# A change to a kernel

A Trainium2 kernel in raw Bass. Each change is traced through the code before it is run; then its result is given, and at the end why.

## The inputs

From the reference program:

~~~python
D_MODEL = 1024
BATCH = 1
SEQ = 512
DEPTH = 1
PLE_DIM = 256
MIX_WIDTH = D_MODEL
ATTN_WIDTH = MIX_WIDTH // 2
SGU_WIDTH = MIX_WIDTH - ATTN_WIDTH
HEAD_DIM = 64
N_ATTN_HEADS = ATTN_WIDTH // HEAD_DIM
N_SGU_GROUPS = 4
SGU_GROUP_DIM = SGU_WIDTH // N_SGU_GROUPS
SGU_CHUNK = 128
DILATION_PAIRS = ((128, 1), (512, 4), (2048, 16))
QBLK = 128
D_FF = ((8 * D_MODEL + 3 * 256 - 1) // (3 * 256)) * 256
PROJ_COLS = 3 * ATTN_WIDTH + 2 * SGU_WIDTH
EPS = 1e-6
NEG = -1e30
DEPTH_2 = 2
N_MIXERS = 2
N_A_LAYERS = (DEPTH_2 + 1) // 2
N_B_LAYERS = DEPTH_2 // 2
Q_BLOCK = 128
SB_HEADS = 16
SB_HEAD_DIM = D_MODEL // SB_HEADS
DSA_HEADS = 16
DSA_LATENT = 128
DSA_V_DIM = D_MODEL // DSA_HEADS
IDX_HEADS = 8
IDX_DIM = 64
TOPK_MAX = 256
DSA_IN = DSA_HEADS * DSA_LATENT + DSA_LATENT + IDX_HEADS * IDX_DIM + IDX_DIM + IDX_HEADS
NUM_BUCKETS = 32
MAX_DISTANCE = 128
FFN_DIM = 2816
CONV_W = 3
RMS_EPS = 1e-6
NEG_2 = -1e30
_drawn_inputs = setup_inputs
def setup_inputs(seed=0):
    out = dict(first_inputs(seed))
    for name, value in second_inputs(seed + 1).items():
        if name != "x":
            out[name + "_2"] = value
    return out
def setup_inputs(seed=0):
    import zlib
    import numpy as np
    out = dict(_drawn_inputs(seed))
    spreads = {}
    factors = {'sgu_ln_g': 3.478,
     'sgu_ln_b': 6.822,
     'b_pe_gate': 8.0,
     'ada_b_2': 6.372,
     'norm_mix_2': 6.356,
     'norm_ffn_2': 4.896,
     'dsa_q_norm_2': 8.0,
     'dsa_k_norm_2': 8.0,
     'rel_bias_2': 5.067,
     'ffn_conv_b_2': 8.0}
    for name, (base, spread) in spreads.items():
        noise = np.random.default_rng([zlib.crc32(name.encode()), seed]).standard_normal(out[name].shape)
        drawn = base * np.exp(spread * noise) if base else spread * noise
        out[name] = __import__('jax').numpy.asarray(drawn.astype(out[name].dtype))
    for name, factor in factors.items():
        out[name] = (out[name] * factor).astype(out[name].dtype)
    return out
~~~

## The kernel

This version passes the check below. Parts that the changes do not touch are left out, as marked.

~~~python
from contextlib import ExitStack
import math
import numpy as np
import concourse.bass as bass
from concourse import mybir
F32 = mybir.dt.float32
F32R = mybir.dt.float32r
BF16 = mybir.dt.bfloat16
U32 = mybir.dt.uint32
ACT = mybir.ActivationFunctionType
ALU = mybir.AluOpType
P = 128
S = 512
D = 1024
DC = D // P
TT = S // P
# ... lines 17 to 23 left out
D_HEADS, D_LAT, D_V = 16, 128, 64
IDX_HEADS, IDX_DIM = 8, 64
TOPK = 128
BUCKETS, MAX_DIST = 32, 128
EPS = 1e-6
NEG = -1e30
TAKEN = -3e38
BLOCK = D
RAW = 4
SPLIT = 4
X_PARTS = 4
MOD = 6 * DC
SPAN = 640
# ... lines 37 to 39 left out
AHEAD = 2
# ... lines 41 to 44 left out
START, _n = {}, 0
for _name, _count in PHASES:
    START[_name] = _n
# ... lines 48 to 71 left out
NORM_GROUPS = {"pre_mix": (8,), "sgu": (4,), "attn": (3, 1), "post_mix": (7, 1), "pre_ffn": (2, 2, 2, 1, 1),
               "post_ffn": (2, 2, 2, 1, 1), "mix0": (7, 1), "ffn0": (7, 1), "mix1": (2, 2, 2, 1, 1), "ffn1": (7, 1)}
NORM_INDEX = {name: n for n, name in enumerate(NORM_GROUPS)}
# ... lines 75 to 80 left out
    before = 0
# ... lines 82 to 91 left out
for _name, _count in VECS:
    VEC[_name] = _n
# ... lines 94 to 100 stand in the diff
        return (stack or ctx).enter_context(nc.sbuf_tensor(name, shape, dt))
    def sem(name):
        return ctx.enter_context(nc.semaphore(name))
    with ctx:
        x = sb("x", [P, DC, S])
        a_hi = sb("a_hi", [P, DC, S], F32R)
        a_lo = sb("a_lo", [P, DC, S], F32R)
        raw = sb("raw", [P, RAW, BLOCK])
        w_hi = sb("w_hi", [P, SPLIT, BLOCK], F32R)
        w_lo = sb("w_lo", [P, SPLIT, BLOCK], F32R)
        big = sb("big", [P, 24, S])
        tmp = sb("tmp", [P, 4, S])
        y = sb("y", [P, DC, S])
        bias = sb("bias", [P, DC, S])
        squares = sb("squares", [P, 2, S])
        square_sum = sb("square_sum", [P, 2, S])
        rms = sb("rms", [P, 5, TT])
# ... lines 118 to 127 left out
        n_stat = 2 * D_HEADS * TT
        neg_max = sb("neg_max", [P, n_stat])
        den = sb("den", [P, n_stat])
        rden = sb("rden", [P, n_stat])
# ... lines 132 to 140 stand in the diff
            sgu_g = sb("sgu_g", [P, P], F32, first)
            sgu_b = sb("sgu_b", [P, P], F32, first)
            bs = sb("bs", [P, GROUPS, P], F32, first)
            ws = sb("ws", [P, GROUPS, P], F32, first)
        with ExitStack() as second:
            probs_t = sb("probs_t", [P, 4, S], F32, second)
# ... lines 147 to 149 left out
        with ExitStack() as second:
            k_lat = sb("k_lat", [P, S], F32, second)
            not_selected = sb("not_selected", [P, TT, S], BF16, second)
            lat_hi = sb("lat_hi", [P, S], F32R, second)
            lat_lo = sb("lat_lo", [P, S], F32R, second)
            ctx.push(second.pop_all())
        bank = [ctx.enter_context(nc.psum_tensor(f"bank{i}", [P, S], F32)) for i in range(8)]
        rstd_bank = bank[5]
        ident = consts[:, 0, :]
        ones = consts[:, 1, :]
# ... lines 160 to 164 left out
        q_rms = squares[:, 0, 0:5 * D_HEADS * TT].rearrange("p (k n) -> p k n", k=5)
# ... lines 166 to 169 left out
        def f32(ap):
            return ap.bitcast(F32)
# ... lines 172 to 174 left out
        high_ready = sem("high_ready")
        split_ready = sem("split_ready")
        block_done = sem("block_done")
        banks_free = {"act": sem("banks_free_act"), "dve": sem("banks_free_dve")}
        down_done = sem("down_done")
# ... lines 180 to 186 stand in the diff
        rms_ready, inverse_step, rstd_ready = sem("rms_ready"), sem("inverse_step"), sem("rstd_ready")
        scaled_ready, hi_ready, lo_ready, lo_pool_ready = sem("scaled_ready"), sem("hi_ready"), sem("lo_ready"), sem("lo_pool_ready")
        x_ready = sem("x_ready")
        z_step, z_std, z_normed = sem("z_step"), sem("z_std"), sem("z_normed")
        ws_masked = sem("ws_masked")
        mixed_ready, mixed_step, sgu_ready = sem("mixed_ready"), sem("mixed_step"), sem("sgu_ready")
        post_step = sem("post_step")
        silu_ready, conv_base, conv_step, hidden_ready = sem("silu_ready"), sem("conv_base"), sem("conv_step"), sem("hidden_ready")
        cond_ready, ada_done, ada_copied, mods_ready = sem("cond_ready"), sem("ada_done"), sem("ada_copied"), sem("mods_ready")
        ada_landed = [sem(f"ada_landed{j}") for j in range(4)]
        pe_ready, gate_ready, gate_step = sem("pe_ready"), sem("gate_ready"), sem("gate_step")
# ... lines 198 to 206 stand in the diff
            eng, before = FREED[name]
            if eng == "x":
                return x_ready, X_AT[name] + n
            return banks_free[eng], 4 + before[eng] + n
        def low_done(name, c):
            if name not in POOL_LOWS:
                return lo_ready, LOW_AT[name] + c + 1
            return (lo_pool_ready, POOL_AT[name] + c // 2 + 1) if c % 2 else (lo_ready, LOW_AT[name] + c // 2 + 1)
        def pe_begin(pe, name):
            before = FREED[name][1]
            pe.wait_ge(banks_free["act"], 4 + before["act"])
            pe.wait_ge(banks_free["dve"], 4 + before["dve"])
        def pe_three_passes(pe, o, lhs_hi, lhs_lo, rhs_hi, rhs_lo, start, stop, **kw):
            pe.matmul(o, lhs_hi, rhs_hi, start=start, stop=False, **kw)
            pe.matmul(o, lhs_hi, rhs_lo, start=False, stop=False, **kw)
            return pe.matmul(o, lhs_lo, rhs_hi, start=False, stop=stop, **kw)
        def pe_tile(pe, name, j, i, first_bank=0, norm=None):
            s = (START[name] + j) % SPLIT
            pe.wait_ge(split_ready, START[name] + 1 + i)
            counter, value = freed(name, i - 3)
            pe.wait_ge(counter, value)
            for k in range(DC):
                if norm and k == DC - 2:
                    pe_sum_group(pe, norm, 0)
                m = pe_three_passes(pe, bank[(j + first_bank) % 4][:], w_hi[:, s, k * P:(k + 1) * P], w_lo[:, s, k * P:(k + 1) * P],
                                    a_hi[:, k, :], a_lo[:, k, :], k == 0, k == DC - 1)
            m.then_inc(block_done, 1)
        def pe_tile_pair(pe, name, j, chunks, high, low, start=True, stop=True):
# ... lines 235 to 315 left out
        def pe_down(pe, name, n, norm=None):
            def chunk(j, i, start=False):
# ... lines 318 to 321 left out
                for c in (4, 5, 6, 7, 0, 1, 2, 3) if start else range(DC):
                    if start and c == 0:
                        pe_begin(pe, {"down1": "pe_proj", "down2": "qi", "down3": "end"}[name])
                    m = pe_three_passes(pe, bank[c][:], w_hi[:, s, c * P:(c + 1) * P], w_lo[:, s, c * P:(c + 1) * P],
                                        hi, lo, start, False, skip_group_check=True)
# ... lines 327 to 348 left out
        def attention(name, heads):
            sems = {k: sem(f"{name}_{k}") for k in
                    ("scores", "scaled", "masked", "exp", "rden", "normed", "turned", "copied", "out", "evac")}
            units = [(2 * pair + side, i) for pair in range(heads // 2) for i in range(TT) for side in range(2)]
# ... lines 353 to 372 stand in the diff
                    u = step - 3
                    h, i = units[u]
                    pe.wait_ge(sems["normed"], u + 1)
                    if u >= 2:
                        pe.wait_ge(sems["copied"], u - 1)
                    for j in range(i + 1):
                        m = pe.transpose(bank[(3, 5)[u % 2]][:, j * P:(j + 1) * P], tmp[:, u % 4, j * P:(j + 1) * P], ident)
                    m.then_inc(sems["turned"], 1)
                if step >= 4 and step % 2:
                    u = step - 4
                    h, i = units[u]
                    pe.wait_ge(sems["copied"], u + 1)
                    if h >= 4 and i == 0:
                        pe.wait_ge(*evacuated(h // 2 - 2))
                    for j in range(i + 1):
                        for side in range(2):
                            o = out_bank(h)[64 * side:64 * side + 64, i * P:(i + 1) * P]
                            m = pe.matmul(o, values(h - 1 + side, j), probs(u - 1 + side)[:, j * P:(j + 1) * P], start=j == 0, stop=j == i)
                            if j == i:
                                m.then_inc(sems["out"], 1)
        def dve_attention(v, sems, units, tables, base, low=None, scaled=False):
            for step in range(len(units) + 5):
                if low is not None and step >= 5 and units[step - 5][0] % 2 and units[step - 5][1] == TT - 1:
                    low(v, units[step - 5][0] // 2)
                if step < len(units):
                    u = step
                    h, i = units[u]
                    cols = P * (i + 1)
                    v.wait_ge(sems["scaled" if scaled else "scores"], u + 1)
# ... lines 402 to 404 left out
                                           -1.0, 3e38, ALU.add, ALU.min, neg_max[:, base + u:base + u + 1]).then_inc(sems["masked"], 1)
# ... lines 406 to 414 left out
        def act_attention(a, sems, units, probs, base, evacuate, scale=None):
            late = scale is not None
            for step in range(len(units) + 3 + late):
                if late and step < len(units):
                    u = step
                    h, i = units[u]
                    cols = P * (i + 1)
                    a.wait_ge(sems["scores"], u + 1)
                    if u >= 4:
                        a.wait_ge(sems["turned"], u - 3)
                    a.activation(tmp[:, u % 4, 0:cols], bank[u % 3][:, 0:cols], ACT.Copy, scale=scale(h, i)).then_inc(sems["scaled"], 1)
                if late <= step < len(units) + late:
                    u = step - late
                    h, i = units[u]
                    cols = P * (i + 1)
                    a.wait_ge(sems["masked"], u + 1)
                    a.activation(tmp[:, u % 4, 0:cols], tmp[:, u % 4, 0:cols], ACT.Exp, bias=neg_max[:, base + u:base + u + 1],
                                 scale=-1.0, accum_out=den[:, base + u:base + u + 1]).then_inc(sems["exp"], 1)
                if 1 + late <= step <= len(units) + late:
                    u = step - 1 - late
                    h, i = units[u]
                    cols = P * (i + 1)
                    a.wait_ge(sems["turned"], u + 1)
                    if u >= 4:
                        a.wait_ge(sems["out"], u - 3)
                    a.activation(probs(u)[:, 0:cols], bank[(3, 5)[u % 2]][:, 0:cols], ACT.Copy).then_inc(sems["copied"], 1)
                if step >= 3 + late:
                    u = step - 3 - late
                    h, i = units[u]
                    if h % 2 and i == TT - 1:
                        a.wait_ge(sems["out"], u + 1)
                        evacuate(a, h // 2)
# ... lines 447 to 458 left out
        def b_slice(flat, slots, h, n, cols=None, at=0):
# ... lines 460 to 463 left out
        def sp_high(h, n, cols=None, at=0):
            return b_slice(hi_flat, 2, h, n, cols, at)
        def sp_low(h, n, cols=None, at=0):
            return b_slice(lo_flat, 2, h, n, cols, at)
        def weight_buf(h, n, cols=None, at=0):
# ... lines 469 to 528 left out
        def dve_low_of_bank(v, name, c, b):
            v.wait_ge(hi_ready, SPLIT_AT[name] + c + 1)
            v.tensor_tensor(a_lo[:, c, :], b[:], f32(a_hi[:, c, :]), ALU.subtract).then_inc(lo_ready, 1)
# ... lines 532 to 557 left out
        def act_square(a, name, c, src):
# ... lines 559 to 564 left out
            else:
                if added >= 2:
                    a.wait_ge(sq_added, added - 1)
# ... lines 568 to 574 stand in the diff
        def dve_inverse(v, steps, sums, width, rms_done, n):
            mean, r, a, b = (steps[:, k, :] for k in range(1, 5))
            v.tensor_scalar(mean, sums, 1.0 / width, EPS, ALU.mult, ALU.add).then_inc(inverse_step, 1)
            v.wait_ge(*rms_done)
            v.reciprocal(r, steps[:, 0, :]).then_inc(inverse_step, 1)
            v.wait_ge(inverse_step, 5 * n + 2)
            v.scalar_tensor_tensor(a, r, -0.5, mean, ALU.mult, ALU.mult).then_inc(inverse_step, 1)
            v.wait_ge(inverse_step, 5 * n + 3)
            v.tensor_tensor(b, a, r, ALU.mult).then_inc(inverse_step, 1)
            v.wait_ge(inverse_step, 5 * n + 4)
            v.scalar_tensor_tensor(mean, b, 1.5, r, ALU.add, ALU.mult).then_inc(inverse_step, 1)
            v.wait_ge(inverse_step, 5 * n + 5)
        def dve_diag(v, name, add=True, wait=True):
# ... lines 588 to 594 left out
        def dve_add_square(v, name, c):
            g, place, added = square_place(name, c)
            if place:
# ... lines 598 to 601 left out
                v.tensor_tensor(group, group, squares[:, added % 2, :], ALU.add).then_inc(sq_added, 1)
# ... lines 603 to 608 stand in the diff
            if shift is None:
                e.tensor_tensor(lo, tmp[:, c % 4, :], hi, ALU.subtract).then_inc(sem_done, 1)
            else:
                e.scalar_tensor_tensor(lo, tmp[:, c % 4, :], shift(c), hi, ALU.add, ALU.subtract).then_inc(sem_done, 1)
# ... lines 613 to 689 left out
        def _(pool):
# ... lines 691 to 701 left out
            def split_stream(first, end):
                turns = (end - first) // RAW
                with pool.Fori(0, turns) as r:
                    for j in range(first, first + RAW):
                        split(j % RAW, j % SPLIT, r * RAW + j, r + j // RAW)
                for b in range(first + turns * RAW, end):
                    split(b % RAW, b % SPLIT, b, b // RAW)
# ... lines 709 to 728 left out
            for h in range(B_HEADS):
                for n in (1, 2, 0):
# ... lines 731 to 733 left out
                    pool.tensor_tensor(sp_low(h, n), soft_buf(h, n), f32(sp_high(h, n)), ALU.subtract).then_inc(b_lo, 1)
            split_stream(START["out2"] + SPLIT, START["gu2"] + AHEAD)
# ... lines 736 to 753 stand in the diff
            pe_tiles(pe, "q")
            pe.wait_ge(z_normed, 2 * 16 + TT)
# ... lines 756 to 811 left out
            pe_down(pe, "down2", 1, norm="mix1")
# ... lines 813 to 851 stand in the diff
            pe.wait_ge(split_ready, START["uv"] + 1)
            for h in range(2):
                for t in range(TT):
                    pe.wait_ge(*freed("uv", 4 * h + t - 3))
                    m = pe_three_passes(pe, bank[t][:], lat_hi[:, t * P:(t + 1) * P], lat_lo[:, t * P:(t + 1) * P],
                                        w_hi[:, s, h * S:(h + 1) * S], w_lo[:, s, h * S:(h + 1) * S], True, True)
# ... lines 858 to 874 stand in the diff
            pe_down(pe, "down3", 2)
        def act_tile(a, name, n, b, dst, func=ACT.Copy, **kw):
            a.wait_ge(block_done, b + 1)
            a.activation(dst, bank[n % 4][:], func, **kw).then_inc(banks_free["act"], 1)
# ... lines 879 to 886 left out
        def act_conv(a, layer):
            phase = "gu2" if layer == 0 else "gu3"
            a.preload_act_table(ACT.Silu)
            def turn(r, split=False):
                for jj in range(2):
                    a.wait_ge(hidden_ready, layer * FC + jj + 1 + 2 * r)
                    for g in range(2):
# ... lines 894 to 896 left out
                        a.activation(tmp[:, n, :], bank[n][:], ACT.Identity, bias=vecs[:, bass.ds(r * 16 + (col + 3), 1)],
                                     scale=vecs[:, bass.ds(r * 16 + (col + 2), 1)]).then_inc(conv_base, 1)
                    counter, value = freed(phase, 2 * jj + 1)
# ... lines 900 to 918 left out
        def _(a):
            a.dma_start(consts[:], consts_in).then_inc(consts_landed, 16)
            a.sem_inc(banks_free["act"], 4)
            a.sem_inc(banks_free["dve"], 4)
            a.sem_inc(hidden_ready, 2)
# ... lines 924 to 930 stand in the diff
            a.dma_start(sgu_b[:], sgu_b_in.partition_broadcast(P)).then_inc(rows_landed, 16)
# ... lines 932 to 938 stand in the diff
            a.wait_ge(rel_row, 1)
            for n in range(2):
                a.activation(y_flat[0:D_HEADS, n * (SPAN // 2):(n + 1) * (SPAN // 2)], bank[6 + n][0:D_HEADS, 0:SPAN // 2],
                             ACT.Copy).then_inc(rel_copied, 1)
# ... lines 943 to 1044 left out
            act_rms(a, "mix1")
            act_high(a, "mix1", DC, shift=lambda c: mod(1, 0, c))
            for c in range(4):
# ... lines 1048 to 1082 stand in the diff
                    if h == 0 or t < 3:
                        a.wait_ge(uv_ready, 4 * h + t + 1)
                    else:
                        a.wait_ge(block_done, START["uv"] + 1)
# ... lines 1087 to 1095 stand in the diff
            act_conv(a, 1)
            act_split_hidden(a, "down3")
# ... lines 1098 to 1115 left out
        def dve_conv(v, layer):
            phase = "gu2" if layer == 0 else "gu3"
            def turn(r, split=False):
                for jj in range(2):
# ... lines 1120 to 1128 left out
                    counter, value = freed(phase, 2 * jj + 2)
# ... lines 1130 to 1138 left out
        def dve_residual(v, update, layer, which, ready, n, norm=None):
# ... lines 1140 to 1148 left out
            if norm:
                dve_add_square(v, norm, DC - 1)
# ... lines 1151 to 1156 stand in the diff
            v.tensor_copy(neg_suffix_r[:], neg_suffix).then_inc(masks_ready, 1)
            dve_diag(v, "pre_mix")
# ... lines 1159 to 1270 left out
            dve_conv(v, 0)
            dve_split_hidden(v, "down2")
# ... lines 1273 to 1283 stand in the diff
            for i in range(1, TT):
                v.memset(big[:, 20 + i, 0:i * P], 0.0).then_inc(index_init, 1)
# ... lines 1286 to 1288 left out
            def index_add(n):
                i, h = 1 + n // IDX_HEADS, n % IDX_HEADS
                cols = P * (i + 1)
                v.wait_ge(relu_ready, n + 1)
                if n == 0:
                    v.wait_ge(wi_taken, 1)
# ... lines 1295 to 1301 stand in the diff
                cols = P * (i + 1)
                scores = big[:, 20 + i, 0:cols]
                if turn == 0:
                    v.wait_ge(index_added, i * IDX_HEADS)
# ... lines 1306 to 1309 left out
                v.match_replace(scores, top8[:], scores, TAKEN).then_inc(top_step, 1)
# ... lines 1311 to 1318 stand in the diff
            v.wait_ge(k_rstd_ready, 1)
# ... lines 1320 to 1337 stand in the diff
            dve_conv(v, 1)
# ... lines 1339 to 1343 left out
    tiles = {"ident": row == col, "ones": np.ones((P, P)), "neg_ones": -np.ones((P, P)),
             "neg_suffix": np.where(row >= col, -1.0, 0.0), "upper": col >= row,
             "causal": np.where(col > row, NEG, 0.0), "strict": np.where(row >= col, NEG, 0.0)}
    return np.stack([np.asarray(tiles[n], np.float32) for n in CONSTS], axis=1)
# ... lines 1348 to 1355 left out
def bucket_onehot():
    dist = np.maximum(np.arange(SPAN) - (P - 1), 0)
    exact = BUCKETS // 2
    nf = np.maximum(dist, 1).astype(np.float32)
# ... lines 1360 to 1366 stand in the diff
def token_blocks(w):
    k, n = w.shape
    return w.reshape(k // 256, 2, P, n // S, S).transpose(3, 0, 2, 1, 4).reshape(-1, P, BLOCK)
# ... lines 1370 to 1374 left out
def weight_stream(a):
    w_in, sb_in, dsa = a["w_in"][0], a["sb_w_in_2"][0], a["dsa_w_in_2"][0]
    o1 = D_HEADS * D_LAT
    o2 = o1 + D_LAT
    o3 = o2 + IDX_HEADS * IDX_DIM
    o4 = o3 + IDX_DIM
    ki = dsa[:, o3:o4]
    parts = {
        "q": tile_blocks(w_in[:, 0:ATT]), "k": tile_blocks(w_in[:, ATT:2 * ATT]), "v": token_blocks(w_in[:, 2 * ATT:3 * ATT]),
        "u": tile_blocks(w_in[:, 3 * ATT:4 * ATT]), "z": token_blocks(w_in[:, 4 * ATT:5 * ATT]),
        "out1": tile_blocks(a["w_out"][0]), "gu1": pair_blocks(a["w_gate_up"][0]), "down1": a["w_down"][0].reshape(FC, P, D),
        "pe_proj": a["w_pe_proj"][0].reshape(2, P, 2, 4, P).transpose(2, 1, 3, 0, 4).reshape(2, P, BLOCK),
        "pe_gate": tile_blocks(a["w_pe_gate"][0]),
# ... lines 1388 to 1395 stand in the diff
    return np.concatenate([parts[name] for name, _ in PHASES], axis=0)
def vectors(a):
    conv_w = a["ffn_conv_w_2"].reshape(2, 3, 2, FC, P)
# ... lines 1399 to 1401 left out
    return np.concatenate(parts, axis=1)
def feature_major(t, n):
    return t.reshape(S, n, P).transpose(2, 1, 0)
def kernel(**inputs):
# ... lines 1406 to 1412 stand in the diff
        "vecs": vectors(a),
        "stream": weight_stream(a),
        "ada": a["ada_w_2"].reshape(2, D, MOD, P).transpose(0, 2, 3, 1).reshape(2 * MOD, P, D),
        "consts": constant_tiles(),
# ... lines 1417 to 1423 stand in the diff
        "ws": a["w_spatial"][0].transpose(2, 0, 1),
# ... lines 1425 to 1435 left out
~~~

## The check

Each version is built for the chip and then run in the instruction-level simulator with its race detector on. The run must end, and the outputs must be finite and agree with the reference within bounds. A version can fail by a data race, a semaphore race, a deadlock, NaN or inf, wrong values, a read of memory that it has not written, or a refusal by the build. The simulator fills memory that was never written with NaN and refuses most reads of bytes that still belong to an earlier tile.

## Change 1, to the kernel above

~~~diff
--- before.py
+++ after.py
@@ -94,7 +94,7 @@
     _n += _count
 N_VECS = _n
 CONSTS = ["ident", "ones", "neg_ones", "neg_suffix", "upper", "causal", "strict"]
-def two_blocks(nc, x_in, p_in, vecs_in, stream_in, ada_in, consts_in, bias_in, onehot_in, rel_in, wi_in,
+def two_blocks(nc, x_in, p_in, vecs_in, stream_in, ada_in, consts_in, bias_in, onehot_in, rel_in,
                sgu_g_in, sgu_b_in, bs_in, ws_in, c_in, scratch, out):
     ctx = ExitStack()
     def sb(name, shape, dt=F32, stack=None):
@@ -132,9 +132,6 @@
         z_stat = sb("z_stat", [P, 16, 6])
         z_mv = sb("z_mv", [P, 16, 2])
         z_rstd = sb("z_rstd", [P, 16])
-        wi_raw = sb("wi_raw", [P, DC * IDX_HEADS])
-        wi_hi = sb("wi_hi", [P, DC, IDX_HEADS], F32R)
-        wi_lo = sb("wi_lo", [P, DC, IDX_HEADS], F32R)
         wi = sb("wi", [P, TT, IDX_HEADS])
         top8 = sb("top8", [P, 8])
         with ExitStack() as first:
@@ -180,7 +177,7 @@
         down_taken = sem("down_taken")
         vecs_landed, consts_landed, bias_landed = sem("vecs_landed"), sem("consts_landed"), sem("bias_landed")
         x_landed = [sem(f"x_landed{j}") for j in range(X_PARTS)]
-        rows_landed, cond_landed, p_landed, wi_landed = sem("rows_landed"), sem("cond_landed"), sem("p_landed"), sem("wi_landed")
+        rows_landed, cond_landed, p_landed = sem("rows_landed"), sem("cond_landed"), sem("p_landed")
         onehot_landed = sem("onehot_landed")
         masks_ready = sem("masks_ready")
         sq_ready, sq_added, group_used = sem("sq_ready"), sem("sq_added"), sem("group_used")
@@ -198,9 +195,11 @@
         index_init = sem("index_init")
         rel_row, rel_copied, rel_stored, tables_landed = sem("rel_row"), sem("rel_copied"), sem("rel_stored"), sem("tables_landed")
         out_stored = sem("out_stored")
-        wi_split, wi_ready, wi_taken = sem("wi_split"), sem("wi_ready"), sem("wi_taken")
+        wi_rows, wi_ready, wi_taken = sem("wi_rows"), sem("wi_ready"), sem("wi_taken")
         relu_ready, index_ready, index_added = sem("relu_ready"), sem("index_ready"), sem("index_added")
-        qsq_ready, qsum_ready, qrms_ready = sem("qsq_ready"), sem("qsum_ready"), sem("qrms_ready")
+        lat_squared, lat_summed, qrms_ready = sem("lat_squared"), sem("lat_summed"), sem("qrms_ready")
+        dq_done, q_squared, q_summed, q_scaled, q_scaled_late, q_turned, q_placed, q_placed_late = (
+            sem(n) for n in ("dq_done", "q_squared", "q_summed", "q_scaled", "q_scaled_late", "q_turned", "q_placed", "q_placed_late"))
         k_rstd_ready, k_scaled = sem("k_rstd_ready"), sem("k_scaled")
         lat_split, uv_ready, selected, top_step = sem("lat_split"), sem("uv_ready"), sem("selected"), sem("top_step")
         def freed(name, n):
@@ -353,20 +352,32 @@
             return sems, units
         a_sems, a_units = attention("a", A_HEADS)
         d_sems, d_units = attention("d", D_HEADS)
-        head_sums = bank[7][:, TT * IDX_HEADS:TT * IDX_HEADS + (D_HEADS + 1) * TT]
+        index_rows = squares[IDX_DIM:IDX_DIM + IDX_HEADS, 1, :]
+        lat_sums = bank[7][:, 0:TT]
+        q_sums = squares[:, 0, 5 * D_HEADS * TT:6 * D_HEADS * TT]
+        def q_columns(g):
+            return slice(4 * TT * g, 4 * TT * (g + 1))
+        def q_tokens(g, t):
+            return big[:, 4 * (g + 1) + t, :] if g < 3 else probs_t[:, t, :]
+        def index_buf(n):
+            return probs_t[:, n % 4, :] if n % 8 < 4 else big[:, 12 + n % 4, :]
         def out_bank(h):
             return bank[6 + (h // 2) % 2]
-        def pe_attention(pe, sems, units, queries, keys, values, probs, mask, evacuated, read="masked"):
+        def pe_attention(pe, sems, units, queries, keys, values, probs, mask, evacuated, ready=()):
             n = len(units)
             for step in range(n + 4):
                 if step < n:
                     h, i = units[step]
                     cols = P * (i + 1)
                     if step >= 3:
-                        pe.wait_ge(sems[read], step - 2)
+                        pe.wait_ge(sems["masked"], step - 2)
+                    if step == 3:
+                        for counter, value in ready:
+                            pe.wait_ge(counter, value)
                     b = bank[step % 3]
-                    m = pe.matmul(b[:, 0:cols], queries(h, i), keys(h, cols), start=True, stop=mask is None)
-                    if mask is not None:
+                    masked = mask is not None and i
+                    m = pe.matmul(b[:, 0:cols], queries(h, i), keys(h, cols), start=True, stop=not masked)
+                    if masked:
                         m = pe.matmul(b[:, 0:cols], ident_b[:], mask(i, cols), start=False, stop=True)
                     m.then_inc(sems["scores"], 1)
                 if 3 <= step < n + 3:
@@ -568,7 +579,7 @@
                 dst = squares[:, added % 2, :]
             a.activation(dst, src, ACT.Square).then_inc(sq_ready, 1)
         def inverse_index(name):
-            return NORM_INDEX[name] + 2 * (name == "ffn1")
+            return NORM_INDEX[name] + 5 * (name == "ffn1")
         def act_rms(a, name):
             a.wait_ge(inverse_step, 5 * inverse_index(name) + 1)
             a.activation(rms[:, 0, :], rms[:, 1, :], ACT.Sqrt).then_inc(rms_ready, 1)
@@ -603,6 +614,10 @@
         def dve_add_squares(v, name):
             for c in range(NORM_CHUNKS[name]):
                 dve_add_square(v, name, c)
+        def scale_queries(e, g, t):
+            q = q_tokens(g, t).rearrange("p (h l) -> p h l", h=4)
+            n = 4 * TT * g + 4 * t
+            return e.tensor_tensor(q, q, q_rms[:, 1, n:n + 4].unsqueeze(2).broadcast_to([P, 4, P]), ALU.mult)
         def write_low(e, sem_done, split, c, shift=None, first=0):
             e.wait_ge(hi_ready, SPLIT_AT[split] + c + 1)
             hi, lo = f32(a_hi[:, first + c, :]), a_lo[:, first + c, :]
@@ -736,18 +751,25 @@
             pool_lows("ffn0")
             split_stream(START["gu2"] + AHEAD, START["qi"] + AHEAD)
             pool_lows("mix1")
-            split_stream(START["qi"] + AHEAD, START["gu3"] + AHEAD)
+            begun = START["qi"] + AHEAD
+            for g in range(2):
+                split_stream(begun, START["dq"] + 4 * g + 11)
+                begun = START["dq"] + 4 * g + 11
+                pool.wait_ge(inverse_step, 5 * (10 + g) + 5)
+                for t in range(TT):
+                    scale_queries(pool, g, t).then_inc(q_scaled, 1)
+            split_stream(begun, START["gu3"] + AHEAD)
             pool_lows("ffn1")
             split_stream(START["gu3"] + AHEAD, N_BLOCKS)
         @block.tensor
         def _(pe):
-            pe.wait_ge(masks_ready, 4)
+            pe.wait_ge(masks_ready, 5)
             pe_norm(pe, "pre_mix")
             pe.wait_ge(onehot_landed, 32)
             big_flat = big[:].rearrange("p c s -> p (c s)")
             for n in range(2):
-                m = pe.matmul(bank[6 + n][0:D_HEADS, 0:SPAN // 2], big_flat[0:BUCKETS, 20 * S + SPAN:20 * S + SPAN + D_HEADS],
-                              big_flat[0:BUCKETS, 20 * S + n * (SPAN // 2):20 * S + (n + 1) * (SPAN // 2)], start=True, stop=True)
+                m = pe.matmul(bank[6 + n][0:D_HEADS, 0:SPAN // 2], big_flat[0:BUCKETS + 1, 20 * S + SPAN:20 * S + SPAN + D_HEADS],
+                              big_flat[0:BUCKETS + 1, 20 * S + n * (SPAN // 2):20 * S + (n + 1) * (SPAN // 2)], start=True, stop=True)
             m.then_inc(rel_row, 1)
             pe_token_tiles(pe, "z")
             pe_tiles(pe, "u")
@@ -813,39 +835,66 @@
             pe_norm(pe, "mix1", 3)
             pe_tiles(pe, "qi", "mix1")
             pe_tiles(pe, "ki")
-            pe.wait_ge(wi_split, 2)
-            for t in range(TT):
-                for k in range(DC):
-                    m = pe_three_passes(pe, bank[7][:, t * 8:(t + 1) * 8], a_hi[:, k, t * P:(t + 1) * P],
-                                        a_lo[:, k, t * P:(t + 1) * P], wi_hi[:, k, :], wi_lo[:, k, :], k == 0, k == DC - 1)
-            m.then_inc(wi_ready, 1)
             def index_scores(n):
                 i, h = 1 + n // IDX_HEADS, n % IDX_HEADS
                 cols = P * (i + 1)
                 if n == 0:
                     pe.wait_ge(*freed("ki", 1))
                     pe.wait_ge(index_init, 8)
+                    pe.wait_ge(wi_taken, 1)
                 if n >= 2:
                     pe.wait_ge(relu_ready, n - 1)
                 pe.matmul(bank[(4, 6)[n % 2]][:, 0:cols], big[:, 16 + h // 2, i * P:(i + 1) * P], tmp[:, 2 + h % 2, 0:cols],
                           start=True, stop=True).then_inc(index_ready, 1)
-            def head_sum(m):
-                pe.wait_ge(qsq_ready, m + 1)
+            def dq_block(g, b):
+                i = 4 * g + b
+                s = (START["dq"] + i) % SPLIT
+                pe.wait_ge(split_ready, START["dq"] + i + 1)
                 for t in range(TT):
-                    p = pe.matmul(head_sums[:, m * TT + t:m * TT + t + 1], tmp[:, m % 2, t * P:(t + 1) * P], ones[:, 0:1],
-                                  start=t == 0, stop=True, skip_group_check=True)
-                p.then_inc(qsum_ready, 1)
-            pe_begin(pe, "lat")
-            pe_tile(pe, "lat", 0, 0)
+                    if b == 0:
+                        pe.wait_ge(*(freed("dq", 4 * (g - 1) + t + 1) if g else freed("lat", t // 3)))
+                    for k2 in range(2):
+                        k = 2 * b + k2
+                        m = pe_three_passes(pe, bank[t][:], a_hi[:, k, t * P:(t + 1) * P], a_lo[:, k, t * P:(t + 1) * P],
+                                            w_hi[:, s, k2 * S:(k2 + 1) * S], w_lo[:, s, k2 * S:(k2 + 1) * S], k == 0, k == DC - 1)
+                    if b == 3 and t < 3:
+                        m.then_inc(dq_done, 1)
+                m.then_inc(block_done, 1)
+            def turn_queries(g):
+                if g == 0:
+                    pe.wait_ge(relu_ready, 3 * IDX_HEADS)
+                else:
+                    pe.wait_ge(q_placed, 4 * g)
+                for t in range(TT):
+                    pe.wait_ge(*((q_scaled, 4 * g + t + 1) if g < 2 else (q_scaled_late, 4 * (g - 2) + t + 1)))
+                    for h in range(4):
+                        m = pe.transpose(bank[(5, 7, 4, 6)[h]][:, t * P:(t + 1) * P], q_tokens(g, t)[:, h * P:(h + 1) * P], ident)
+                        if t == TT - 1:
+                            m.then_inc(q_turned, 1)
+            pe.wait_ge(*freed("lat", -1))
+            pe_tile(pe, "lat", 0, 0, first_bank=3)
+            pe.wait_ge(wi_rows, 1)
+            for t in range(TT):
+                m = pe.transpose(bank[4][:, t * IDX_HEADS:(t + 1) * IDX_HEADS], index_rows[:, t * P:(t + 1) * P],
+                                 ident[IDX_DIM:IDX_DIM + IDX_HEADS, IDX_DIM:IDX_DIM + IDX_HEADS])
+            m.then_inc(wi_ready, 1)
             for i in range(D_HEADS):
-                pe_tile(pe, "dq", i % 4, i, first_bank=1)
+                dq_block(i // 4, i % 4)
+                if i == 0:
+                    pe.wait_ge(lat_squared, 1)
+                    for t in range(TT):
+                        m = pe.matmul(lat_sums[:, t:t + 1], tmp[:, 0, t * P:(t + 1) * P], ones[:, 0:1],
+                                      start=t == 0, stop=True, skip_group_check=True)
+                    m.then_inc(lat_summed, 1)
                 if i == 1:
                     pe.wait_ge(inverse_step, 5 * 9 + 5)
                     pe_spread_rows(pe).then_inc(k_rstd_ready, 1)
-                head_sum(i)
-                for n in range(4 * i, min(4 * i + 4, 3 * IDX_HEADS)):
+                for n in {0: range(6), 1: range(6, 12), 2: range(12, 18), 5: range(18, 24)}.get(i, ()):
                     index_scores(n)
-            head_sum(D_HEADS)
+                if i in (8, 12, 14):
+                    if i == 8:
+                        pe.wait_ge(k_scaled, 1)
+                    turn_queries((8, 12, 14).index(i))
             pe_begin(pe, "uv")
             pe.wait_ge(lat_split, 3)
             s = START["uv"] % SPLIT
@@ -858,17 +907,17 @@
                     if h == 0 or t < 3:
                         m.then_inc(uv_ready, 1)
             m.then_inc(block_done, 1)
+            turn_queries(3)
             pe.wait_ge(*freed("uv", 8))
             pe.wait_ge(selected, 4)
-            pe.wait_ge(k_scaled, 1)
-            pe.wait_ge(inverse_step, 5 * 10 + 1)
+            pe.wait_ge(q_placed, 12)
             pe_attention(pe, d_sems, d_units,
                          lambda h, i: big[:, h, i * P:(i + 1) * P],
                          lambda h, cols: k_lat[:, 0:cols],
                          lambda h, j: big[:, 16 + 2 * j + h // 8, 64 * (h % 8):64 * (h % 8) + 64],
                          lambda u: probs_t[:, u % 4, :],
                          lambda i, cols: not_selected[:, i, 0:cols],
-                         lambda c: low_done("dattn", c), read="scaled")
+                         lambda c: low_done("dattn", c), ready=((q_placed, 14), (q_placed_late, 2)))
             pe_tiles(pe, "out3", "dattn", norm="ffn1")
             pe_norm(pe, "ffn1", 1)
             pe_tiles(pe, "gu3", "ffn1")
@@ -924,7 +973,7 @@
             a.sem_inc(ada_copied, 1)
             act_squares(a, "pre_mix", [x[:, c, :] for c in range(DC)], lambda c: (x_landed[c * X_PARTS // DC], 16))
             a.preload_act_table(ACT.Sqrt)
-            a.dma_start(big[0:BUCKETS, 20:22, :].rearrange("p c s -> p (c s)")[:, 0:SPAN], onehot_in).then_inc(onehot_landed, 16)
+            a.dma_start(big[0:BUCKETS + 1, 20:22, :].rearrange("p c s -> p (c s)")[:, 0:SPAN], onehot_in).then_inc(onehot_landed, 16)
             a.dma_start(big[0:BUCKETS, 20:22, :].rearrange("p c s -> p (c s)")[:, SPAN:SPAN + D_HEADS], rel_in).then_inc(onehot_landed, 16)
             act_rms(a, "pre_mix")
             a.dma_start(sgu_g[:], sgu_g_in.partition_broadcast(P)).then_inc(rows_landed, 16)
@@ -932,7 +981,6 @@
             a.dma_start(bs[:].rearrange("p g i -> p (g i)"), bs_in.partition_broadcast(P)).then_inc(rows_landed, 16)
             a.dma_start(ws[:], ws_in).then_inc(rows_landed, 16)
             a.dma_start(cond[:], c_in.partition_broadcast(P)).then_inc(cond_landed, 16)
-            a.dma_start(wi_raw[:], wi_in).then_inc(wi_landed, 16)
             a.dma_start(bias[:], bias_in).then_inc(bias_landed, 16)
             a.dma_start(big[:, 22:24, :], p_in).then_inc(p_landed, 16)
             act_high(a, "pre_mix", DC)
@@ -1048,35 +1096,66 @@
                 act_tile(a, "qi", c, START["qi"] + c, big[:, 16 + c, :])
             a.wait_ge(block_done, START["ki"] + 1)
             a.activation(tmp[0:64, 2, :], bank[0][0:64, :], ACT.Copy)
-            a.activation(tmp[64:P, 3, :], bank[0][64:P, :], ACT.Copy).then_inc(banks_free["act"], 1)
-            a.wait_ge(wi_ready, 1)
-            a.activation(wi[:].rearrange("p t h -> p (t h)"), bank[7][:, 0:TT * IDX_HEADS], ACT.Copy,
-                         scale=IDX_HEADS ** -0.5).then_inc(wi_taken, 1)
-            def head_square(m):
-                b = START["lat"] if m == 0 else START["dq"] + m - 1
-                a.wait_ge(block_done, b + 1)
-                if m >= 2:
-                    a.wait_ge(qsum_ready, m - 1)
-                a.activation(tmp[:, m % 2, :], bank[m % 4][:], ACT.Square).then_inc(qsq_ready, 1)
-                if m == 0:
-                    a.activation(lat_hi[:], bank[0][:], ACT.Copy).then_inc(lat_split, 1)
-                a.activation(k_lat[:] if m == 0 else big[:, m - 1, :], bank[m % 4][:], ACT.Copy).then_inc(banks_free["act"], 1)
+            a.activation(index_rows, bank[0][IDX_DIM:IDX_DIM + IDX_HEADS, :], ACT.Copy).then_inc(wi_rows, 1)
+            a.activation(tmp[64:P, 3, :], bank[0][0:64, :], ACT.Copy).then_inc(banks_free["act"], 1)
             def index_relu(n):
                 cols = P * (2 + n // IDX_HEADS)
                 a.wait_ge(index_ready, n + 1)
-                if n >= 4:
-                    a.wait_ge(index_added, n - 3)
-                a.activation(probs_t[:, n % 4, 0:cols], bank[(4, 6)[n % 2]][:, 0:cols], ACT.Relu).then_inc(relu_ready, 1)
-            head_square(0)
-            for m in range(1, D_HEADS + 1):
-                head_square(m)
-                if m == 1:
-                    a.wait_ge(inverse_step, 5 * 9 + 1)
-                    a.activation(rms[:, 0, :], rms[:, 1, :], ACT.Sqrt).then_inc(qrms_ready, 1)
-                for n in range(4 * m - 4, min(4 * m, 3 * IDX_HEADS)):
-                    index_relu(n)
-            a.wait_ge(inverse_step, 5 * 10 + 1)
-            a.activation(q_rms[:, 0, :], q_rms[:, 1, :], ACT.Sqrt).then_inc(qrms_ready, 1)
+                if n >= 8:
+                    a.wait_ge(index_added, n - 7)
+                a.activation(index_buf(n)[:, 0:cols], bank[(4, 6)[n % 2]][:, 0:cols], ACT.Relu).then_inc(relu_ready, 1)
+            def token_copies(g):
+                for t in range(TT):
+                    if t < 3:
+                        a.wait_ge(dq_done, 3 * g + t + 1)
+                    else:
+                        a.wait_ge(block_done, START["dq"] + 4 * g + 4)
+                    a.activation(q_tokens(g, t), bank[t][:], ACT.Copy).then_inc(banks_free["act"], 1)
+            def token_squares(g, t):
+                for h in range(4):
+                    n = 4 * TT * g + 4 * t + h
+                    m = a.activation(tmp[:, h % 2, 0:P], q_tokens(g, t)[:, h * P:(h + 1) * P], ACT.Square, accum_out=q_sums[:, n:n + 1])
+                if t == TT - 1:
+                    m.then_inc(q_squared, 1)
+            def q_root(g):
+                a.wait_ge(inverse_step, 5 * (10 + g) + 1)
+                a.activation(q_rms[:, 0, q_columns(g)], q_rms[:, 1, q_columns(g)], ACT.Sqrt).then_inc(qrms_ready, 1)
+            def place_queries(g, heads=range(4)):
+                for h in heads:
+                    a.wait_ge(q_turned, 4 * g + h + 1)
+                    a.activation(big[:, 4 * g + h, :], bank[(5, 7, 4, 6)[h]][:], ACT.Copy).then_inc(q_placed, 1)
+            a.wait_ge(block_done, START["lat"] + 1)
+            a.activation(tmp[:, 0, :], bank[3][:], ACT.Square).then_inc(lat_squared, 1)
+            a.activation(lat_hi[:], bank[3][:], ACT.Copy).then_inc(lat_split, 1)
+            a.activation(k_lat[:], bank[3][:], ACT.Copy).then_inc(banks_free["act"], 1)
+            a.wait_ge(wi_ready, 1)
+            a.activation(wi[:].rearrange("p t h -> p (t h)"), bank[4][:, 0:TT * IDX_HEADS], ACT.Copy,
+                         scale=IDX_HEADS ** -0.5).then_inc(wi_taken, 1)
+            a.wait_ge(inverse_step, 5 * 9 + 1)
+            a.activation(rms[:, 0, :], rms[:, 1, :], ACT.Sqrt).then_inc(qrms_ready, 1)
+            for n in range(18):
+                index_relu(n)
+            token_copies(0)
+            a.wait_ge(lat_summed, 1)
+            for t in range(TT):
+                token_squares(0, t)
+            for n in range(18, 3 * IDX_HEADS):
+                index_relu(n)
+            q_root(0)
+            token_copies(1)
+            for t in range(2):
+                token_squares(1, t)
+            place_queries(0)
+            for t in range(2, TT):
+                token_squares(1, t)
+            q_root(1)
+            a.wait_ge(index_added, 3 * IDX_HEADS)
+            token_copies(2)
+            place_queries(1)
+            q_root(2)
+            place_queries(2)
+            token_copies(3)
+            q_root(3)
             a.wait_ge(selected, 4)
             for h in range(2):
                 for t in range(TT):
@@ -1087,9 +1166,8 @@
                     a.activation(big[:, 16 + 2 * t + h, :], bank[t][:], ACT.Copy).then_inc(banks_free["act"], 1)
             def d_evacuate(a, c):
                 a.activation(a_hi[:, c, :], bank[6 + c % 2][:], ACT.Copy).then_inc(hi_ready, 1)
-            a.wait_ge(inverse_step, 5 * 11)
-            act_attention(a, d_sems, d_units, lambda u: probs_t[:, u % 4, :], n_stat // 2, d_evacuate,
-                          scale=lambda h, i: q_rms[:, 1, h * TT + i:h * TT + i + 1])
+            place_queries(3, range(2))
+            act_attention(a, d_sems, d_units, lambda u: probs_t[:, u % 4, :], n_stat // 2, d_evacuate)
             act_x_squares(a, "ffn1", "out3")
             act_rms(a, "ffn1")
             act_high(a, "ffn1", DC, shift=lambda c: mod(1, 3, c))
@@ -1151,6 +1229,7 @@
         @block.vector
         def _(v):
             v.wait_ge(consts_landed, 16)
+            v.memset(big[BUCKETS:BUCKETS + 1, 21, SPAN - S:SPAN - S + D_HEADS], NEG).then_inc(masks_ready, 1)
             v.tensor_copy(ident_b[:], ident).then_inc(masks_ready, 1)
             v.tensor_copy(strict_b[:], strict).then_inc(masks_ready, 1)
             v.tensor_copy(neg_ones_r[:], neg_ones).then_inc(masks_ready, 1)
@@ -1273,11 +1352,7 @@
             dve_residual(v, "down2", 0, 5, lambda c: wait_down(v, 1, c), 8, "mix1")
             dve_diag(v, "mix1", add=False)
             dve_scale_split(v, "mix1", "mix1", DC, lambda c: x[:, c, :], lambda c: gains[:, 2, c:c + 1], lambda c: mod(1, 0, c))
-            v.wait_ge(wi_landed, 16)
-            v.tensor_copy(wi_hi[:].rearrange("p k h -> p (k h)"), wi_raw[:]).then_inc(wi_split, 1)
-            v.wait_ge(wi_split, 1)
-            v.tensor_tensor(wi_lo[:].rearrange("p k h -> p (k h)"), wi_raw[:], f32(wi_hi[:]).rearrange("p k h -> p (k h)"),
-                            ALU.subtract).then_inc(wi_split, 1)
+            v.wait_ge(*low_done("mix1", DC - 2))
             v.wait_ge(*low_done("mix1", DC - 1))
             v.memset(tmp[64:P, 2, :], 0.0).then_inc(index_init, 1)
             v.memset(tmp[0:64, 3, :], 0.0).then_inc(index_init, 1)
@@ -1295,7 +1370,7 @@
                     v.wait_ge(index_init, 8)
                 else:
                     v.wait_ge(index_added, n)
-                v.scalar_tensor_tensor(big[:, 20 + i, 0:cols], probs_t[:, n % 4, 0:cols], wi[:, i, h:h + 1], big[:, 20 + i, 0:cols],
+                v.scalar_tensor_tensor(big[:, 20 + i, 0:cols], index_buf(n)[:, 0:cols], wi[:, i, h:h + 1], big[:, 20 + i, 0:cols],
                                        ALU.mult, ALU.add).then_inc(index_added, 1)
             def top_round(n):
                 i, turn = 1 + n // (TOPK // 8), n % (TOPK // 8)
@@ -1311,8 +1386,10 @@
                 if turn == TOPK // 8 - 1:
                     v.wait_ge(top_step, 2 * n + 2)
                     v.tensor_scalar(not_selected[:, i, 0:cols], scores, TAKEN, NEG, ALU.not_equal, ALU.mult).then_inc(selected, 1)
-            v.wait_ge(qsum_ready, 1)
-            dve_inverse(v, rms, head_sums[:, 0:TT], D_LAT, (qrms_ready, 1), 9)
+            def q_inverse(g):
+                dve_inverse(v, q_rms[:, :, q_columns(g)], q_sums[:, q_columns(g)], D_LAT, (qrms_ready, 2 + g), 10 + g)
+            v.wait_ge(lat_summed, 1)
+            dve_inverse(v, rms, lat_sums, D_LAT, (qrms_ready, 1), 9)
             v.wait_ge(lat_split, 2)
             v.wait_ge(*freed("lat", 1))
             v.tensor_tensor(lat_lo[:], k_lat[:], f32(lat_hi[:]), ALU.subtract).then_inc(lat_split, 1)
@@ -1320,18 +1397,35 @@
             v.scalar_tensor_tensor(k_lat[:], k_lat[:], kq_gain[:, 0:1], rstd_bank[:], ALU.mult, ALU.mult).then_inc(k_scaled, 1)
             for i in range(1, TT):
                 for n in range((i - 1) * IDX_HEADS, i * IDX_HEADS):
+                    if n == 20:
+                        v.wait_ge(q_squared, 1)
+                        q_inverse(0)
                     index_add(n)
                     if i > 1:
                         for turn in range(2):
                             top_round((i - 2) * (TOPK // 8) + 2 * (n % IDX_HEADS) + turn)
             for n in range(2 * (TOPK // 8), 3 * (TOPK // 8)):
+                if n == 2 * (TOPK // 8) + 4:
+                    v.wait_ge(q_squared, 2)
+                    q_inverse(1)
                 top_round(n)
-            v.wait_ge(qsum_ready, D_HEADS + 1)
-            dve_inverse(v, q_rms, head_sums[:, TT:TT * (D_HEADS + 1)], D_LAT, (qrms_ready, 2), 10)
+            for g in range(2, 4):
+                for t in range(TT):
+                    v.wait_ge(*freed("dq", 4 * g + t + 1))
+                    for h in range(4):
+                        n = 4 * TT * g + 4 * t + h
+                        q = q_tokens(g, t)[:, h * P:(h + 1) * P]
+                        v.tensor_tensor_reduce(tmp[:, 2 + h % 2, 0:P], q, q, 1.0, 0.0, ALU.mult, ALU.add, q_sums[:, n:n + 1]).then_inc(q_summed, 1)
+                v.wait_ge(q_summed, 4 * TT * (g - 1))
+                q_inverse(g)
+                for t in range(TT):
+                    scale_queries(v, g, t).then_inc(q_scaled_late, 1)
+            for h in range(2, 4):
+                v.wait_ge(q_turned, 12 + h + 1)
+                v.tensor_copy(big[:, 12 + h, :], bank[(5, 7, 4, 6)[h]][:]).then_inc(q_placed_late, 1)
             v.wait_ge(tables_landed, 32)
             dve_attention(v, d_sems, d_units, lambda h, cols: (y if h < 8 else bias)[:, h % 8, cols - 1::-1], n_stat // 2,
-                          low=lambda v, c: dve_low_of_bank(v, "dattn", c, bank[6 + c % 2]),
-                          scaled=True)
+                          low=lambda v, c: dve_low_of_bank(v, "dattn", c, bank[6 + c % 2]))
             dve_residual(v, "out3", 1, 2, lambda c: v.wait_ge(block_done, START["out3"] + c + 1), 4, "ffn1")
             dve_diag(v, "ffn1", add=False)
             dve_scale_split(v, "ffn1", "ffn1", DC, lambda c: x[:, c, :], lambda c: gains[:, 3, c:c + 1], lambda c: mod(1, 3, c))
@@ -1360,7 +1454,8 @@
     large = exact + (np.log(nf / np.float32(exact)) / np.float32(math.log(MAX_DIST / exact)) * (BUCKETS - exact)).astype(np.int32)
     bucket = np.where(dist < exact, dist, np.minimum(large, BUCKETS - 1))
     hot = (np.arange(BUCKETS)[:, None] == bucket[None, :]) & (np.arange(SPAN) >= P - 1)[None, :]
-    return hot.astype(np.float32)
+    ahead = (np.arange(SPAN) < P - 1)[None, :]
+    return np.concatenate([hot, ahead]).astype(np.float32)
 def tile_blocks(w):
     k, n = w.shape
     return w.reshape(k // P, P, n // P, P).transpose(2, 1, 0, 3).reshape(n // P, P, k)
@@ -1388,8 +1483,8 @@
         "bq": tile_blocks(sb_in[:, 0:D]), "bk": tile_blocks(sb_in[:, D:2 * D]), "bv": token_blocks(sb_in[:, 2 * D:3 * D]),
         "out2": tile_blocks(a["sb_w_out_2"][0]),
         "gu2": pair_blocks(a["ffn_w_up_2"][0]), "down2": a["ffn_w_down_2"][0].reshape(FC, P, D),
-        "qi": tile_blocks(dsa[:, o2:o3]), "ki": tile_blocks(np.concatenate([ki, ki], axis=1)), "lat": tile_blocks(dsa[:, o1:o2]),
-        "dq": tile_blocks(dsa[:, 0:o1]), "uv": a["dsa_w_uv_2"][0].transpose(1, 0, 2).reshape(1, P, BLOCK),
+        "qi": tile_blocks(dsa[:, o2:o3]), "ki": tile_blocks(np.concatenate([ki, dsa[:, o4:], ki[:, IDX_HEADS:]], axis=1)), "lat": tile_blocks(dsa[:, o1:o2]),
+        "dq": token_blocks(dsa[:, 0:o1]), "uv": a["dsa_w_uv_2"][0].transpose(1, 0, 2).reshape(1, P, BLOCK),
         "out3": tile_blocks(a["dsa_w_out_2"][0]),
         "gu3": pair_blocks(a["ffn_w_up_2"][1]), "down3": a["ffn_w_down_2"][1].reshape(FC, P, D),
     }
@@ -1406,7 +1501,6 @@
     import concourse.bacc as bacc
     from concourse.bass_utils import run_bass_kernel_spmd
     a = {k: np.asarray(v) for k, v in inputs.items()}
-    wi = a["dsa_w_in_2"][0][:, -IDX_HEADS:]
     arrays = {
         "x": feature_major(a["x"][0], DC),
         "p": feature_major(a["p"][0, 0], PLE // P),
@@ -1417,7 +1511,6 @@
         "bias": first_bias(),
         "onehot": bucket_onehot(),
         "rel": a["rel_bias_2"],
-        "wi": wi.reshape(DC, P, IDX_HEADS).transpose(1, 0, 2).reshape(P, DC * IDX_HEADS),
         "sgu_g": a["sgu_ln_g"][0],
         "sgu_b": a["sgu_ln_b"][0],
         "bs": a["b_spatial"][0].reshape(-1),
~~~

### Trace

1. The diff in order.
   - The signature loses `wi_in`; `wi_raw/wi_hi/wi_lo` and `wi_landed` go.
   - New semaphores: `wi_rows`, `lat_squared`, `lat_summed`, `dq_done`, and the `q_*` set.
   - New helpers: `index_rows` in `squares[64:72,1,:]`, `q_sums` in `squares[:,0,320:384]`, `q_tokens` in big 4..15 and `probs_t`, `index_buf` in `probs_t` and big 12..15.
   - `pe_attention` gains `ready` and drops the mask matmul for i = 0.
   - `inverse_index("ffn1")` becomes 9+5. `scale_queries` is added.
   - Pool splits in three streams with query scaling between.
   - PE: table matmul with K = 33, `wi` by transpose into bank 4, token-major `dq_block`, `turn_queries` into banks 5, 7, 4, 6.
   - ACT: new chain of copies, squares, roots and placements. DVE: one NEG memset, four query inverses, late squares and scaling.
   - Host: `ahead` row, `ki` block carrying `wi`, `dq` as token blocks.

2. Are the host layouts right? The `ki` block has 64+8+56 = 128 columns, so bank 0 rows 64..71 hold `wi`. The second key copy reads `bank[0][0:64]`, which avoids the polluted rows. `token_blocks` on [1024, 2048] gives 16 blocks of [P, 2, 512], and `k = 2*b + k2` matches. The array order without `wi` matches the signature. Closed.

3. Is the table right? Flat column 20*S+640 is big[.,21,128], which is `SPAN - S` = 128, on partition 32, a quadrant start. The memset covers 16 columns; the onehot DMA fills columns 0..639 of 33 rows and the rel DMA rows 0..31. PE waits `masks_ready` 5 and `onehot_landed` 32. Positions below 127 mean negative distance and get -1e30, so causality for i = 0 is carried by the table. For i > 0 the sum is at most -2e30 in size, finite. Whether the first attention passes a mask is in a left-out line.

4. Bank starts. qi uses banks 0..3, ki bank 0, lat bank 3. `freed("lat", -1)` leaves only the ki release outstanding, so bank 3 is free. `dq_block(0)` waits `freed("lat", 0)` for t = 0..2 and `freed("lat", 1)` for t = 3. For g = 2, bank t waits 4*1+t+1, the copy of group 1. Closed.

5. The `wi` transposes: input and identity both start at partition 64, output [128, 8] at 8t in bank 4. `wi_rows` orders the producer and `wi_taken` holds index score 0, the next writer of bank 4. Closed.

6. Inverse numbering: k is 9, groups 10..13, ffn1 14. `qrms_ready` reaches 1, then 2+g in ACT's order. `q_summed` is 16 for g = 2 and 32 for g = 3, matching `4 * TT * (g - 1)`. Closed.

7. Can the engines deadlock? First trips: PE gives `lat_summed` after block 0; DVE begins inverse 9; ACT takes the root and starts relu 0. PE scores 6..11 follow block 1, which follows inverse value 50. ACT relu 17 needs `index_added` 10. DVE reaches n = 18, which needs relu 19; ACT gives that after `token_squares(0, ...)`, and PE gives scores 18..23 after block 5. DVE at n = 20 needs `q_squared` 1, already given, then root 0, which ACT takes after relu 23 (needs `index_added` 16). Closed.
   Middle: Pool splits through dq+10, needing block dq+6 done, then waits 55. PE turns group 0 after block 8. Pool then splits through dq+14, waits 60, scales group 1; PE turns it after block 12, whose banks need `token_copies(2)`, which ACT issues after `index_added` 24. Group 2 turns after block 14 with `q_placed` 8 and `q_scaled_late` 4. Block 15 is split by Pool's third stream.
   Last: uv, then `turn_queries(3)` with `q_placed` 12 and `q_scaled_late` 8. ACT places two heads to 14, DVE two to 2. No cycle.

8. Buffer reuse. `index_buf(8)` reuses `probs_t[:,0]` after `index_added` 1. `token_copies(2)` overwrites big 12..15 after `index_added` 24. `place_queries(1)` overwrites big 4..7 after `q_turned` 5, past the group 0 transposes. Bank 5 is reused after `k_scaled`, bank 7 after inverse value 50, banks 4 and 6 after `relu_ready` 24. Attention's banks 3, 5, 6, 7 come after `ready` values 14 and 2. `tmp[:,0]` is overwritten by ACT only after `lat_summed`. Closed.

9. Added ACT neighbours. `token_copies(0)` writes `a.activation(q_tokens(g, t), bank[t][:], ACT.Copy).then_inc(banks_free["act"], 1)`, so big 4..7. `token_squares(0, t)` then reads `q_tokens(g, t)[:, h * P:(h + 1) * P]` on ACT. Which wait covers the copy's completion? The only one between is `a.wait_ge(lat_summed, 1)`. PE raises that after `dq_block(0)`, before the copies exist, so it proves nothing about them. ACT never waits on `banks_free["act"]` here.

10. Group 1: `token_copies(1)` writes big 8..11, and `token_squares(1, 0)` and `(1, 1)` follow with no wait at all. Squares for t = 2, 3 come after `place_queries(0)`, whose `q_turned` 1 follows PE's block 8, which waited `freed("dq", 4 + t + 1)` for every t; those are covered. The first two are not.

11. Does FIFO issue on ACT close it? The Trainium skill's Vector page says a same-engine read-after-write is not made safe by the drain, reports a ScalarE accumulator output read stale by the next op, and says the vendor's compiler wants a semaphore for such an edge. One intervening op was enough on silicon for the measured DVE case, which is a measurement and not a declared order. The kernel follows the strict rule elsewhere: `v.wait_ge(inverse_step, 5 * n + 2)` between DVE steps, and `v.wait_ge(q_summed, ...)` before the late inverse. For groups 2 and 3 DVE does the squares behind `freed("dq", 4 * g + t + 1)`, the very increment ACT ignores for its own reads. The edge stays open.

12. The same look at the DVE additions: `tensor_tensor_reduce` has the argument form used in attention; sums are read after `q_summed`; scaling comes after 5n+5. Junk writes to `tmp[:, 2 + h % 2]` are overwrites nobody reads. Pool's scaling waits for the inverse, which implies ACT's squares are done.

13. Weighing. Layouts, counts, bank reuse and the wait graph hold. The one access pair that no semaphore orders is ACT's copy into big 4..7 (and 8, 9) against ACT's following square reads. If the detector treats ScalarE as it treats VectorE, that is met on every schedule as a data race; if it credits ScalarE's queue with completion order, the version should pass. The forecast is a data race on `q_tokens`, with real doubt.

Verdict before the run: it fails with a data race (chance of passing: 42 in 100).

### Result

The version failed with a data race.

~~~text
RaceCondition: Single-core race (core 0)
READ(big) without proper synchronization with prior op WRITE(big) which is Activation instruction #743, but this READ is only synchronized with Activation instructions through #740.
Prior Instruction I-8689 : ACT Activation wait:S[dq_done]>=1 out=[dt.float32@big_set+2048:[[12288, 128], [1, 512]]] in=[dt.float32@bank0_set:[[512, 128], [1, 512]], 0, 1, 0] func=ActivationFunctionType.Copy  update:S[banks_free_act]++1
Current Instruction I-8697 : ACT Activation wait:S[lat_summed]>=1 out=[dt.float32@tmp_set:[[2048, 128], [1, 128]], dt.float32@squares_set+320:[[1024, 128], [1, 1]]] in=[dt.float32@big_set+2048:[[12288, 128], [1, 128]], 0, 1, 0] func=ActivationFunctionType.Square 
~~~

## Trying a fix

Steps 9 and 10 found it: Activation #743 is `token_copies(0)` at t = 0, writing big from element 2048; I-8697 is the first square reading it after `lat_summed`. Each square batch needs its own copy's count, including group 1, so the wait belongs in `token_squares`.

~~~diff
--- before.py
+++ after.py
@@ -1113,4 +1113,5 @@
                     a.activation(q_tokens(g, t), bank[t][:], ACT.Copy).then_inc(banks_free["act"], 1)
             def token_squares(g, t):
+                a.wait_ge(*freed("dq", 4 * g + t + 1))
                 for h in range(4):
                     n = 4 * TT * g + 4 * t + h
~~~

`freed("dq", 4 * g + t + 1)` is the count that PE and DVE already use for copy (g, t), and ACT raises it before the wait, so no cycle forms. All eight square batches gain completed copies. What remains is whether the repeated overwrites of `tmp[:, h % 2, 0:P]` on ACT, and of `tmp[:, 2 + h % 2, 0:P]` on DVE, are accepted in queue order, or whether values or a left-out line hide another fault. Chance of passing: 70 in 100.

The patched version failed with a data race.

~~~text
RaceCondition: Single-core race (core 0)
WRITE(tmp) without proper synchronization with prior op WRITE(tmp) which is Activation instruction #747, but this WRITE is only synchronized with Activation instructions through #743.
Prior Instruction I-8698 : ACT Activation wait:S[banks_free_act]>=79 out=[dt.float32@tmp_set:[[2048, 128], [1, 128]], dt.float32@squares_set+320:[[1024, 128], [1, 1]]] in=[dt.float32@big_set+2048:[[12288, 128], [1, 128]], 0, 1, 0] func=ActivationFunctionType.Square 
Current Instruction I-8700 : ACT Activation out=[dt.float32@tmp_set:[[2048, 128], [1, 128]], dt.float32@squares_set+322:[[1024, 128], [1, 1]]] in=[dt.float32@big_set+2304:[[12288, 128], [1, 128]], 0, 1, 0] func=ActivationFunctionType.Square 
~~~

### A second try, on top of the first

The first fault is gone: the prior square I-8698 now carries the wait for `banks_free_act` 79, and no read of big is reported. A fault that it hid shows. The prior line names Activation #747, the h = 0 square of t = 0; I-8700 is h = 2, since its sum goes to column 322 and its input is at 2304. Both write `tmp[:, 0, 0:P]` through `h % 2`. Nothing waits between them, so ACT is synchronized only through copy #743. The change's `token_squares` line set it off. While the scratch stays `tmp[:, h % 2, 0:P]`, a repair must complete square n - 2 before square n. Counting every square in `q_squared` supplies that; its DVE waits then become 16 and 32. The late `tensor_tensor_reduce` repeats the slip on `tmp[:, 2 + h % 2, 0:P]`, where `q_summed` already counts each reduction and only a wait is missing.

~~~diff
--- before.py
+++ after.py
@@ -1116,7 +1116,8 @@
                 for h in range(4):
                     n = 4 * TT * g + 4 * t + h
-                    m = a.activation(tmp[:, h % 2, 0:P], q_tokens(g, t)[:, h * P:(h + 1) * P], ACT.Square, accum_out=q_sums[:, n:n + 1])
-                if t == TT - 1:
-                    m.then_inc(q_squared, 1)
+                    if n >= 2:
+                        a.wait_ge(q_squared, n - 1)
+                    a.activation(tmp[:, h % 2, 0:P], q_tokens(g, t)[:, h * P:(h + 1) * P], ACT.Square,
+                                 accum_out=q_sums[:, n:n + 1]).then_inc(q_squared, 1)
             def q_root(g):
                 a.wait_ge(inverse_step, 5 * (10 + g) + 1)
@@ -1400,5 +1401,5 @@
                 for n in range((i - 1) * IDX_HEADS, i * IDX_HEADS):
                     if n == 20:
-                        v.wait_ge(q_squared, 1)
+                        v.wait_ge(q_squared, 4 * TT)
                         q_inverse(0)
                     index_add(n)
@@ -1408,5 +1409,5 @@
             for n in range(2 * (TOPK // 8), 3 * (TOPK // 8)):
                 if n == 2 * (TOPK // 8) + 4:
-                    v.wait_ge(q_squared, 2)
+                    v.wait_ge(q_squared, 8 * TT)
                     q_inverse(1)
                 top_round(n)
@@ -1417,4 +1418,6 @@
                         n = 4 * TT * g + 4 * t + h
                         q = q_tokens(g, t)[:, h * P:(h + 1) * P]
+                        if n >= 8 * TT + 2:
+                            v.wait_ge(q_summed, n - 8 * TT - 1)
                         v.tensor_tensor_reduce(tmp[:, 2 + h % 2, 0:P], q, q, 1.0, 0.0, ALU.mult, ALU.add, q_sums[:, n:n + 1]).then_inc(q_summed, 1)
                 v.wait_ge(q_summed, 4 * TT * (g - 1))
~~~

Squares run n = 0 to 31 in order, so `q_squared` n - 1 covers square n - 2, the last writer of the same half of `tmp`. On DVE the same arithmetic starts at n = 32. Every new wait asks for increments already issued on its own engine, so no cycle forms. DVE still waits for whole groups, at 16 and 32. The remaining risk is another unordered pair further on, or wrong values, neither reached by a run so far. Chance of passing: 73 in 100.

The patched version passed the check.

The pass bears out both causes. The patch cures the faults and keeps the change; a third square can no longer overlap the first, and it was not run on a chip. "Each square batch needs its own copy's count" is too wide: step 10 shows (1, 2) and (1, 3) already covered. "The prior line names Activation #747": that number is in the headline, while the prior line names I-8698. No run tested the DVE wait alone.

## Why change 1 failed

Two rules decide. The first message shows that a read needs a semaphore path to its own engine's earlier write, or an explicit drain; issue order gives none. The second shows that two writes of the same bytes on one engine other than TensorE need such a path or drain too, even where nobody reads the scratch. The message also shows that a wait credits ACT with a whole prefix of its instructions, so the count of a later copy or square covers the earlier ones.

Before the change, `head_square` read PSUM banks behind `block_done`, and reused `tmp[:, m % 2, :]` only after `qsum_ready`, an increment that PE gave after reading it. The new squares read ACT's own copies and have no reader of their scratch, so neither protection is left.

Chip harm is unclear. The Trainium skill's VectorE page calls a same-engine read-after-write unsafe without a semaphore, yet its measured stale reads vanished with one intervening DVE op. Here three copies stand between copy and square. For the overlapping scratch writes the values are not read.

The trace in hindsight. The forecast was right. Step 9 decided it: the pair, the buffer and the useless `lat_summed` wait are those of the first message. The result settles the doubt left in step 13: ACT's issue order is not credited as completion.

Step 12 is false in closing on "Junk writes to `tmp[:, 2 + h % 2]` are overwrites nobody reads": h = 0 and h = 2 write the same bytes with no wait between them, an unordered write pair. ACT's `tmp[:, h % 2, 0:P]` has the same flaw, which step 8 missed and the second run reported.

Step 13 is false in "The one access pair that no semaphore orders" for the same cause. The patched version orders both scratch pairs; that the DVE pair would have been reported is likely, not run.

Step 7 is false in "block 1, which follows inverse value 50": PE runs `dq_block(0, 1)` first and waits for inverse value 50 after it, before scores 6..11, which leaves the absence of a cycle unchanged. Step 3 rightly left the first attention's mask open, as it rests on a left-out line.

To carry over. When a change makes an engine read back what it wrote itself, find an explicit drain between the two, or a wait on an increment that the writing instruction or a later compute instruction on that engine gives, or on another engine's increment that is itself ordered after such a one, as `q_turned` is for squares (1, 2) and (1, 3), and check repeated scratch outputs as well, even those nobody reads. A wait on another engine's earlier event covers neither.
